# A change to a kernel

A Trainium2 kernel in Tile. Each change is traced through the code before it is run; then its result is given, and at the end why.

## The inputs

From the reference program:

~~~python
D_MODEL = 1024
BATCH = 1
SEQ = 1024
DEPTH = 1
DEC_BATCH = 8
DEC_SEQ = 8
PAST_LEN = 4096
PAGE_SIZE = 128
N_HEADS = 16
N_KV_HEADS = 4
HEAD_DIM = 64
Q_PER_KV = N_HEADS // N_KV_HEADS
ATTN_WIDTH = N_HEADS * HEAD_DIM
KV_WIDTH = N_KV_HEADS * HEAD_DIM
WINDOW = 128
BLOCK = 128
SSM_WIDTH = D_MODEL // 2
SSM_GROUP = 16
SSM_GROUPS = SSM_WIDTH // SSM_GROUP
SSM_STATE = 64
DT_MIN = 1e-3
DT_MAX = 1e-1
D_FF = 2816
IN_WIDTH = ATTN_WIDTH + 2 * KV_WIDTH + SSM_WIDTH + 2 * D_MODEL
SPLIT_POINTS = (
    ATTN_WIDTH,
    ATTN_WIDTH + KV_WIDTH,
    ATTN_WIDTH + 2 * KV_WIDTH,
    ATTN_WIDTH + 2 * KV_WIDTH + SSM_WIDTH,
    ATTN_WIDTH + 2 * KV_WIDTH + SSM_WIDTH + D_MODEL,
)
RMS_EPS = 1e-6
NEG_BIG = -1e30
kernel_name = 'hybrid_swa_sink_s5_macaron_step'
~~~

The reference program's inputs, by name, type and shape:

~~~text
x_prompt: float32 [1, 1024, 1024]
x_sample: float32 [8, 8, 1024]
cache_k_win: float32 [1, 8, 128, 4, 64]
cache_v_win: float32 [1, 8, 128, 4, 64]
state_ssm_re: float32 [1, 8, 32, 64]
state_ssm_im: float32 [1, 8, 32, 64]
ffn_a_norm: float32 [1, 1024]
ffn_a_gate: float32 [1, 1024, 2816]
ffn_a_up: float32 [1, 1024, 2816]
ffn_a_down: float32 [1, 2816, 1024]
mix_norm: float32 [1, 1024]
w_in: float32 [1, 1024, 4096]
attn_sinks: float32 [1, 16]
ssm_lambda_re: float32 [1, 32, 64]
ssm_lambda_im: float32 [1, 32, 64]
ssm_log_dt: float32 [1, 32]
ssm_b_re: float32 [1, 32, 64, 16]
ssm_b_im: float32 [1, 32, 64, 16]
ssm_c_re: float32 [1, 32, 16, 64]
ssm_c_im: float32 [1, 32, 16, 64]
ssm_d: float32 [1, 512]
glu_a: float32 [1, 512, 1024]
glu_b: float32 [1, 512, 1024]
w_out: float32 [1, 1024, 1024]
ffn_b_norm: float32 [1, 1024]
ffn_b_gate: float32 [1, 1024, 2816]
ffn_b_up: float32 [1, 1024, 2816]
ffn_b_down: float32 [1, 2816, 1024]
final_norm: float32 [1024]
~~~

## The kernel

This version passes the check below. Parts that the changes do not touch are left out, as marked.

~~~python
import math
from contextlib import ExitStack
import concourse.bass as bass
import concourse.tile as tile
from concourse import mybir
F32 = mybir.dt.float32
F32R = mybir.dt.float32r
AF = mybir.ActivationFunctionType
# ... lines 9 to 15 stand in the diff
NG = 32
PI2 = 2.0 * math.pi
C14 = round(PI2 * 2 ** 14) / 2 ** 14
MAG = 1.5 * 2 ** 23
# ... lines 20 to 26 left out
C_ID, C_SW, C_IO, C_SG, C_NS, C_PM, C_N1 = 0, 128, 256, 384, 385, 386, 388
M_P, M_SC, M_SN, M_SEL, C_N2 = 0, 384, 512, 1024, 1088
NEG = -8e30
def constants():
    import numpy as np
    p = np.arange(128)
    c1 = np.zeros((128, C_N1), np.float32)
# ... lines 34 to 51 left out
    return c1, c2
class Kern:
    def __init__(s, ctx, tc, a, o):
        s.ctx, s.tc, s.nc, s.a, s.o = ctx, tc, tc.nc, a, o
        E = ctx.enter_context
        s.cst = E(tc.tile_pool(name="cst", bufs=1))
        s.per = E(tc.tile_pool(name="per", bufs=1))
# ... lines 59 to 64 stand in the diff
        s.np, s.poprate = 0.0, 1.0
        s.rate = 0.0
        s.acc = 0.0
    def bank(s, tag, name):
        return s.psum.tile([128, 512], F32, tag=tag, bufs={"d": 3, "a": 2, "b": 2, "m": 1}[tag], name=name)
    def B(s, shape, name, dt=F32R):
        return s.per.tile(shape, dt, tag="B", bufs=NB, name=name)
    def t(s, name, n=408):
        return s.per.tile([128, n], F32, tag="t", bufs=6, name=name)
    def sm(s, shape, name, dt=F32):
        return s.per.tile(shape, dt, tag="s", bufs=5, name=name)
    def small(s, shape, name, bufs=1):
        return s.per.tile(shape, F32, tag="sm_" + name, bufs=bufs, name=name)
    def dr(s, shape, name):
        return s.dram.tile(shape, F32, name=name)
# ... lines 80 to 91 stand in the diff
    def pop(s, n=1):
        for _ in range(n):
            if s.pending:
                s.pending.pop(0)()
    def flush(s):
        while s.pending:
            s.pending.pop(0)()
    def tiles_of(s, c):
        n = CH[c][1]
        return [(i, min(128, n - i * 128)) for i in range((n + 127) // 128)]
    def consts(s):
        nc = s.nc
        s.c1 = s.cst.tile([128, C_N1], F32, name="c1")
        nc.scalar.dma_start(s.c1[:, C_ID:C_ID + 128], s.a["c1"][:, C_ID:C_ID + 128])
        one = s.cst.tile([128, 1], F32, name="one")
        nc.vector.memset(one, 0.0)
        nc.scalar.activation(one, one, AF.Silu)
        s.id = s.c1[:, C_ID:C_ID + 128]
        s.sgn = s.c1[:, C_SG:C_SG + 1]
        s.gains = s.cst.tile([128, 4, KC], F32, name="gains")
        for i, n in enumerate(("ffn_a_norm", "mix_norm", "ffn_b_norm", "final_norm")):
# ... lines 113 to 129 stand in the diff
        for i, m in s.tiles_of(c):
            s.nc.tensor.transpose(ps[:, i * 128:i * 128 + m], r[:m, i:i + 1].to_broadcast([m, 128]), s.id[:m, :m])
# ... lines 132 to 229 stand in the diff
        if m == 0:
            s.sq[c] = s.t(f"sqsum{ph}_{c}")
            nc.scalar.activation(s.sq[c][:, :n], s.x[m][:, o:o + n], AF.Square)
            return
        t = s.t(f"sqt{ph}_{c}_{m}")
        nc.scalar.activation(t[:, :n], s.x[m][:, o:o + n], AF.Square)
        s.sq_flush()
        s.sqp = c, n, t
    def sq_flush(s):
        if s.sqp:
# ... lines 240 to 246 stand in the diff
        def one():
            ps = s.bank("m", f"ssp{ph}_{c}")
            for i, m in s.tiles_of(c):
                nc.tensor.matmul(ps[:m, i:i + 1], sq[:, i * 128:i * 128 + m], s.ones, start=True, stop=True)
            ms = s.small([128, 3], "ms", 2)
            for i, m in s.tiles_of(c):
                if m < 128:
                    nc.vector.memset(ms[:, i:i + 1], 1.0)
                nc.vector.tensor_scalar(ms[:m, i:i + 1], ps[:m, i:i + 1], 1.0 / D, 1e-6, op0=OP.mult, op1=OP.add)
            st["r"] = s.rstd_of(c, ms, ph)
        def two():
            st["rbc"] = s.spread(c, st["r"], ph)
        def h(k):
# ... lines 260 to 333 stand in the diff
            s.makeh(c)
    def d_unit(s, ph, js, last=None):
        nc = s.nc
        stt = {}
        class U:
            st = stt
            def load(u):
                st = u.st
                for j in js:
# ... lines 343 to 352 stand in the diff
                o, n = CH[c]
                u.n = getattr(u, "n", 0) + 1
# ... lines 355 to 361 stand in the diff
                    order = [(0, 0), (0, 1), (1, 0), (1, 1), (0, 2), (1, 2)] + [(m, c) for m in range(2, KC) for c in range(3)]
                    for i, (m, c) in enumerate(order):
                        yield from u.one(m, c)
                        if i % 2:
                            yield
                    return
                for c in range(3):
                    for m in range(KC):
                        yield from u.one(m, c)
                        s.sq_add(c, m, last[0])
                        yield
                    s.sq_flush()
                    s.pending += s.norm_steps(c, *last)
        return U()
    def last_unit(s, ph, js):
        nc = s.nc
        V, A, TE = nc.vector, nc.scalar, nc.tensor
        u = s.d_unit(ph, js)
        st = u.st
        xt, rs = {}, {}
        def main():
# ... lines 383 to 394 left out
            for i in range(9):
# ... lines 396 to 399 left out
                two = s.small([128, 2], "ssq2", 2)
# ... lines 401 to 413 left out
        def rstd(i, m, two):
            ms, rs[i] = s.small([128, 1], "msf", 2), s.small([128, 1], "rf", 2)
            V.tensor_add(ms[:m], two[:m, 0:1], two[:m, 1:2])
            V.tensor_scalar(ms[:m], ms[:m], 1.0 / D, 1e-6, op0=OP.mult, op1=OP.add)
            nc.gpsimd.tensor_tensor(rs[i][:m], ms[:m], s.mhalf[:m, 0:1], op=OP.pow)
# ... lines 419 to 426 left out
        u.main = main
        return u
    def ssm_setup(s):
        nc, a = s.nc, s.a
        V, A = nc.vector, nc.scalar
# ... lines 432 to 435 left out
        free = list(range(34))
        def P():
# ... lines 438 to 462 left out
        ps = s.bank("m", "lamT")
# ... lines 464 to 476 left out
        for _ in range(4):
            yield
        V.scalar_tensor_tensor(c, ldt, ECORR, p0, op0=OP.mult, op1=OP.mult)
# ... lines 480 to 483 left out
        p1 = P()
        nc.gpsimd.tensor_tensor(p1, e, ld, op=OP.pow)
# ... lines 486 to 497 left out
        hf, z, s2, c2, sn, cs = P(), P(), P(), P(), P(), P()
        V.tensor_scalar(hf, r, 0.5, None, op0=OP.mult)
# ... lines 500 to 506 left out
        V.scalar_tensor_tensor(s2, s2, 1.0, hf, op0=OP.add, op1=OP.mult)
        V.tensor_scalar(c2, c2, 1.0, None, op0=OP.add)
        V.scalar_tensor_tensor(sn, s2, 2.0, c2, op0=OP.mult, op1=OP.mult)
# ... lines 510 to 512 left out
        V.tensor_scalar(t8, ang, 8.0, None, op0=OP.mult)
        p8, q8 = turns(t8)
        yield
        V.tensor_scalar(rhi, p8, M14, None, op0=OP.add)
        V.tensor_scalar(rhi, rhi, M14, None, op0=OP.subtract)
# ... lines 518 to 520 left out
        V.scalar_tensor_tensor(c, ld, ECORR, p1, op0=OP.mult, op1=OP.mult)
# ... lines 522 to 535 left out
        den, rd, nr, fr, fi, t1, t2 = hf, z, s2, c2, sn, cs, ang
# ... lines 537 to 541 left out
        V.tensor_scalar(nr, ar, 1.0, None, op0=OP.subtract)
# ... lines 543 to 553 left out
        def bc(x, n):
            return x.unsqueeze(1).to_broadcast([128, n, 32])
# ... lines 556 to 569 left out
        sg, ns = s.sgn, s.c1[:, C_NS:C_NS + 1]
        V.tensor_copy(s.keep[:, 1, :], AR[:, 8, :])
        V.tensor_scalar(s.keep[:, 2, :], AI[:, 8, :], sg, None, op0=OP.mult)
        V.tensor_scalar(EI, EI, sg, None, op0=OP.mult)
        V.tensor_scalar(AR, AR, ns, None, op0=OP.mult)
# ... lines 575 to 577 left out
        for q in range(8):
# ... lines 579 to 591 left out
            S, W = s.sm([128, 4, 8, 16], f"S{q}"), s.sm([128, 4, 8, 16], f"W{q}")
# ... lines 593 to 607 left out
            C, W = s.sm([128, 4, 9, 16], f"C{q}"), s.sm([128, 4, 9, 16], f"W2{q}")
# ... lines 609 to 668 left out
        s.U = []
# ... lines 670 to 690 left out
        ps = s.bank("m", "h0T")
# ... lines 692 to 699 left out
    def tab_load(s, i):
        g, n = s.batches[i]
        t1, t2, t3 = (s.B([128, n, w], f"tab{x}_{i}", F32) for x, w in ((1, 320), (2, 256), (3, 256)))
# ... lines 703 to 705 left out
    def ssm_core(s):
        nc = s.nc
        V, A = nc.vector, nc.scalar
        s.yd = s.dr([128, NG, 136], "yd")
        batches, tabs, load = s.batches, s.tabs, s.tab_load
        st = {}
        def u(g):
            return s.U[g // 8][:, g % 8, :]
        def front(i):
            g, n = batches[i]
            t1, _, t3 = tabs[i]
# ... lines 717 to 736 left out
            p1, p2 = s.sm([128, n, 137], f"p1_{i}"), s.sm([128, n, 128], f"p2_{i}")
# ... lines 738 to 744 left out
        def back(i):
            g, n = batches[i]
            t1, t2, _ = tabs[i]
            p1, p2 = st[i]
# ... lines 749 to 759 left out
        for _ in range(10):
# ... lines 761 to 775 left out
        V = nc.vector
        f = s.fend
        ps = s.bank("m", "endp")
# ... lines 779 to 794 left out
        ps = s.bank("m", "ends_p")
# ... lines 796 to 803 left out
    def u_unit(s, ms):
        nc = s.nc
        st = {}
        class U:
            def load(u):
                for m in ms:
                    s.wtile(s.a["w_in"][0, :, 1536 + m * 128:1664 + m * 128], f"wu{m}", st, m)
            def prep(u):
                for m in ms:
                    s.wsplit(st, m, [128, KC, 128], f"wu{m}")
# ... lines 814 to 820 stand in the diff
                            nc.sync.dma_start(s.xd[k], s.x[k])
                    for m in ms:
                        ps = s.bank("d", f"psu_{m}_{c}")
                        yield from s.mm3(ps[:, :n], s.hops(st[m], c))
                        if c == 0:
                            ur[m] = s.B([128, 8, 136], f"ur{m}", F32)
                        dst = ur[m].rearrange("p s b -> p b s")
                        np_ = n if c < 2 else 256
                        nc.scalar.activation(dst[:, 8 + o // 8:8 + (o + np_) // 8, :], ps[:, :np_].rearrange("p (b s) -> p b s", s=8), AF.Copy)
# ... lines 830 to 840 left out
    def kv_unit(s):
        nc = s.nc
        st = {}
        class U:
            def load(u):
                for q in range(4):
                    r = s.B([128, 2, 512], f"rkv{q}", F32)
                    nc.sync.dma_start(r, s.a["w_in"][0, q * 256:(q + 1) * 256, 1024:1536].rearrange("(k p) f -> p k f", p=128))
                    st[q] = r
            def prep(u):
                for q in range(4):
                    s.wsplit(st, q, [128, 2, 512], f"wkv{q}")
                    yield
            def main(u):
# ... lines 855 to 868 left out
                for j, n in enumerate(("cache_k_win", "cache_v_win")):
                    nc.sync.dma_start(s.o[4 + j][0, :, 0:120], s.a[n][0, :, 8:128])
        return U()
    def col_unit(s, col, name, evac, end=None):
        st = {}
        class U:
            def load(u):
                s.wtile(s.a["w_in"][0, :, col:col + 128], name, st, 0)
            def prep(u):
# ... lines 878 to 884 stand in the diff
                    yield
                if end:
                    end()
        return U()
# ... lines 889 to 895 left out
    def ga_unit(s, f):
        def evac(c, o, n, ps):
            A = s.nc.scalar
# ... lines 899 to 903 left out
    def q_unit(s, f):
        g, pair = divmod(f, 2)
        def evac(c, o, n, ps):
            A, V = s.nc.scalar, s.nc.vector
            if c == 0:
                s.Q[f] = s.B([128, D], f"qe{f}"), s.B([128, D], f"qo{f}")
            E, O = s.Q[f]
# ... lines 911 to 952 left out
    def attn_period(s, g):
        nc = s.nc
        V, A, TE = nc.vector, nc.scalar, nc.tensor
# ... lines 956 to 964 left out
        for i in range(8):
            sm = s.B([128, 4, 256], f"sm{g}_{i}", F32)
            mx, nm, es, sm4 = (s.small([128, 4], n, 3) for n in ("mx", "nm", "es", "sum4"))
# ... lines 968 to 1023 left out
    def attn_late(s, g, i, sm):
        nc = s.nc
        V, A, TE = nc.vector, nc.scalar, nc.tensor
# ... lines 1027 to 1065 left out
        for _ in range(3):
# ... lines 1067 to 1086 left out
    def attn_sample(s):
        nc, a = s.nc, s.a
        V, A, TE = nc.vector, nc.scalar, nc.tensor
        kn, kc = s.kn, s.kc
        vn, KN = kn[0:64, 512:768], kn[:, 768:1024].rearrange("p (g k) -> p g k", g=4)
        KT, P, PT, Z = {}, {}, {}, {}
        at = s.sm([128, 8, 8, 8], "sat")
# ... lines 1094 to 1101 left out
        def score(b):
# ... lines 1103 to 1108 left out
            mx, mn, nm, es, sm1 = (s.small([128, 1], n, 3) for n in ("smx", "smn", "snm", "ses", "ssum"))
# ... lines 1110 to 1115 left out
        def norm(b):
            p, sm1, es = P[b]
# ... lines 1118 to 1142 left out
        ps = s.bank("b", "knT")
# ... lines 1144 to 1173 left out
    def y_split(s):
        s.yh, s.yl = [], []
        for k in range(4):
            y = s.yr[k].rearrange("p t b -> p b t")
            hi, lo = s.B([128, T], f"yh{k}"), s.B([128, T], f"yl{k}")
# ... lines 1179 to 1185 left out
    def glu_unit(s, m):
        nc = s.nc
        V, A = nc.vector, nc.scalar
        st = {}
        class U:
            def load(u):
                r = s.B([128, 2, 4, 128], f"rglu{m}", F32)
                for i, n in enumerate(("glu_a", "glu_b")):
                    nc.sync.dma_start(r[:, i], s.a[n][0, :, m * 128:(m + 1) * 128].rearrange("(k p) f -> p k f", p=128))
                st[0] = r
                st["ts"], st["m1"] = s.B([128, T], f"tsl{m}", F32), s.B([128, T], f"m1l{m}", F32)
                nc.sync.dma_start(st["ts"], s.tsd[m])
                nc.sync.dma_start(st["m1"], s.m1d[m])
            def prep(u):
                s.wsplit(st, 0, [128, 2, 4, 128], f"wglu{m}")
                g3 = st["m1"][:, D:T].rearrange("p (b t) -> p b t", t=8)
                V.scalar_tensor_tensor(g3, g3, 1.0, s.sat[:, :, m, :], op0=OP.add, op1=OP.mult)
# ... lines 1203 to 1209 stand in the diff
                        yield from s.mm3(ps[:, :n], [(wh[:, i, k, :], wl[:, i, k, :], s.yh[k][:, o:o + n], s.yl[k][:, o:o + n]) for k in range(4)], 6)
                        if i:
                            A.activation(r[:, :n], ps[:, :n], AF.Tanh, scale=0.5)
                        yield
# ... lines 1214 to 1225 stand in the diff
        class U:
            def load(u):
                for m in ms:
                    s.wtile(s.a["w_out"][0, :, m * 128:(m + 1) * 128], f"wo{m}", st, m)
            def prep(u):
                for m in ms:
# ... lines 1232 to 1248 stand in the diff
        while s.np >= 1.0:
            s.np -= 1.0
            s.pop()
        if s.side is not None:
            s.acc += s.rate
            while s.acc >= 1.0:
                s.acc -= 1.0
                if next(s.side, "end") == "end":
                    s.side = None
                    break
    def drain_side(s):
        if s.side is not None:
# ... lines 1261 to 1288 stand in the diff
            if hasattr(u, "end"):
# ... lines 1290 to 1303 stand in the diff
        main = u.main
        def run():
            before()
            yield from main()
        u.main = run
    if after:
        u.end = after
    return u
# ... lines 1312 to 1321 stand in the diff
    s.makeh = makeh
    def side(gen, rate):
        def f():
            s.drain_side()
# ... lines 1326 to 1340 stand in the diff
    gs = [s.gs_unit(m) for m in range(KC)]
    units += gs[:3]
    q = [s.q_unit(f) for f in range(KC)]
    ga = [s.ga_unit(f) for f in range(KC)]
# ... lines 1345 to 1348 left out
    at(q[0], before=attn_begin)
    units += q[:2]
    for g in range(4):
        def period(g=g):
# ... lines 1353 to 1360 left out
            yield from s.y_split()
        blk = [ga[2 * g], ga[2 * g + 1]] + (q[2 * g + 2:2 * g + 4] if g < 3 else gs[3:])
        at(blk[0], before=side(period, 0.8 if g < 3 else 1.3))
        units += blk
    def merge_begin():
        s.drain_side()
    glu = [s.glu_unit(m) for m in range(KC)]
    at(glu[0], before=merge_begin)
# ... lines 1369 to 1391 stand in the diff
        'ssm_lambda_re', 'ssm_lambda_im', 'ssm_log_dt', 'ssm_b_re', 'ssm_b_im', 'ssm_c_re', 'ssm_c_im',
        'ssm_d', 'glu_a', 'glu_b', 'w_out', 'ffn_b_norm', 'ffn_b_gate', 'ffn_b_up', 'ffn_b_down', 'final_norm']
_OUTS = [(1, 1024, 1024), (8, 8, 1024), (1, 1, 128, 4, 64), (1, 1, 128, 4, 64), (1, 8, 128, 4, 64), (1, 8, 128, 4, 64),
         (1, 1, 32, 64), (1, 1, 32, 64), (1, 8, 32, 64), (1, 8, 32, 64)]
def kernel(**inputs):
    import numpy as _np
    import concourse.bacc as _bacc
    from concourse.bass_utils import run_bass_kernel_spmd as _run
    nc = _bacc.Bacc("TRN2", target_bir_lowering=False, num_devices=1)
    c1, c2 = constants()
# ... lines 1402 to 1406 left out
    for i, shape in enumerate(_OUTS):
        outs.append(nc.dram_tensor(f"out_{i}_dram", shape, F32, kind="ExternalOutput").ap())
# ... lines 1409 to 1412 left out
~~~

## The check

Each version is built for the chip and then run in the instruction-level simulator with its race detector on. The run must end, and the outputs must be finite and agree with the reference within bounds. A version can fail by a data race, a semaphore race, a deadlock, NaN or inf, wrong values, a read of memory that it has not written, or a refusal by the build. The simulator fills memory that was never written with NaN and refuses most reads of bytes that still belong to an earlier tile. Tile gives a tile its slot at its first write; tiles of one tag take their slots in the order in which the code first writes them, while other ready work may be reordered; a deadlock over slots is found when the kernel is built. The race detector takes semaphore waits and drains, with what follows from them, as order. Queue order serves between TensorE's matmuls and transposes, except in the row-tile case below; on another engine it does not order a compute instruction's write after an earlier compute instruction's read, whatever the distance. It also counts as data races, when nothing orders them, two engines on one PSUM bank and 32-partition quadrant, reads included; two matmuls from different row tiles of one tiling mode into one bank and quadrant; and two Pool instructions in which different Q7 cores both read or both write the same 16 partitions, the cores being counted from each operand's start partition. A wait on an engine's compute instruction covers its earlier compute instructions. Most reads of SBUF or PSUM bytes last written under another tensor's name are refused, padding included.

## Change 1, to the kernel above

~~~diff
--- before.py
+++ after.py
@@ -9,7 +9,10 @@
 OP = mybir.AluOpType
 D = 1024
 KC = 8
-CH = ((0, 384), (384, 384), (768, 320))
+QC = 272
+HC = 2 * QC
+CH = {0: (0, 384), 1: (384, 384), 2: (768, 320), 10: (0, QC), 11: (QC, QC), 12: (2 * QC, QC), 13: (3 * QC, QC)}
+CP, CQ = (0, 1, 2), (10, 11, 12, 13)
 NFF = 22
 T = 1088
 NB = 43
@@ -59,6 +62,7 @@
         s.psum = E(tc.tile_pool(name="psum", bufs=1, space=bass.MemoryType.PSUM))
         s.dram = E(tc.tile_pool(name="dram", bufs=1, space=bass.MemoryType.DRAM))
         E(tc.manual_schedule())
+        s.hh, s.hl = {}, {}
         s.pending = []
         s.sq, s.sqp = {}, None
         s.side = None
@@ -80,12 +84,12 @@
     def split(s, raw, hi, lo, eng=None):
         s.nc.scalar.activation(hi, raw, AF.Copy)
         (eng or s.nc.vector).tensor_sub(lo, raw, hi.bitcast(F32))
-    def mm3(s, ps, ops, every=8):
+    def mm3(s, ps, ops, every=8, more=False):
         n = 3 * len(ops)
         i = 0
         for wh, wl, xh, xl in ops:
             for w, x in ((wh, xh), (wh, xl), (wl, xh)):
-                s.nc.tensor.matmul(ps, w, x, start=i == 0, stop=i == n - 1)
+                s.nc.tensor.matmul(ps, w, x, start=i == 0 and not more, stop=i == n - 1, skip_group_check=more)
                 i += 1
                 if i % every == 0 and i < n:
                     yield
@@ -113,17 +117,13 @@
             g = s.a[n] if n == "final_norm" else s.a[n][0]
             with nc.allow_non_contiguous_dma(reason="one gain per feature"):
                 nc.gpsimd.dma_start(s.gains[:, i, :], g.rearrange("(k p) -> p k", p=128))
-        s.mhalf = s.cst.tile([128, 3], F32, name="mhalf")
+        s.mhalf = s.cst.tile([128, 5], F32, name="mhalf")
         nc.vector.memset(s.mhalf, -0.5)
         s.ones = s.cst.tile([128, 1], F32, name="ones")
         nc.vector.memset(s.ones, 1.0)
-        s.x = [s.B([128, T], f"x{k}", F32) for k in range(KC)]
-    def htiles(s, ph):
-        s.hh = [s.B([128, T], f"hh{k}_{ph}") for k in range(KC)]
-        s.hl = [s.B([128, T], f"hl{k}_{ph}") for k in range(KC)]
     def rstd_of(s, c, ms, ph):
         r = s.small([128, 3], "rstd", 2)
-        s.nc.gpsimd.tensor_tensor(r, ms, s.mhalf, op=OP.pow)
+        s.nc.gpsimd.tensor_tensor(r, ms, s.mhalf[:, 0:3], op=OP.pow)
         return r
     def spread(s, c, r, ph):
         ps = s.bank("m", f"rbc{ph}_{c}")
@@ -132,98 +132,160 @@
         return ps
     def h_of(s, c, k, rbc, g, eng=None):
         o, n = CH[c]
+        if k not in s.hh:
+            s.hh[k], s.hl[k] = s.B([128, T], f"hh{k}"), s.B([128, T], f"hl{k}")
         t = s.t(f"hraw{g}_{c}_{k}")
         s.nc.vector.scalar_tensor_tensor(t[:, :n], s.x[k][:, o:o + n], s.gains[:, g, k:k + 1], rbc[:, :n], op0=OP.mult, op1=OP.mult)
         s.split(t[:, :n], s.hh[k][:, o:o + n], s.hl[k][:, o:o + n], eng or s.nc.gpsimd)
-    def load_x(s, c):
-        nc = s.nc
-        for i in range(3 * c, 3 * c + 3):
+    def hsplit(s, sub, op, raw, eng):
+        hi, lo = s.B([128, 4, QC], f"{op}h{sub}"), s.B([128, 4, QC], f"{op}l{sub}")
+        s.split(raw, hi, lo, eng)
+        s.hop[sub, op] = hi, lo
+    def hop_steps(s, sub, R):
+        V, P = s.nc.vector, s.nc.gpsimd
+        t = {}
+        def sum(n, a, b, into, eng):
+            def f():
+                x = s.B([128, 4, QC], f"{n}raw{sub}", F32) if into is None else R[into]
+                eng.tensor_sub(x, get(a), get(b))
+                t[n] = x
+            return f
+        def get(k):
+            return t[k] if k in t else R[k]
+        def h(n, k, eng=V):
+            return lambda: s.hsplit(sub, n, get(k), eng)
+        return [h("b11", (0, 0)), sum("t1", (1, 0), (0, 0), None, V), sum("t2", (1, 1), "t1", None, V), h("t2", "t2"), h("t1", "t1"),
+                sum("t3", (1, 1), (1, 0), (1, 0), P), h("b21", (0, 1)), h("t3", "t3"), sum("t4", (0, 1), "t2", (0, 1), P),
+                h("b22", (1, 1)), h("t4", "t4")]
+    def need_op(s, sub, op):
+        while (sub, op) not in s.hop:
+            s.pop()
+        return s.hop[sub, op]
+    def quarters(s, sub):
+        return {(e, i): s.B([128, 4, QC], f"raw{e}{i}_{sub}", F32) for e in range(2) for i in range(2)}
+    def normed(s, c):
+        sub, e = divmod(c - 10, 2)
+        o = CH[c][0]
+        if e == 0:
+            s.R = s.quarters(sub)
+        R = s.R
+        def raw(k, rbc):
+            s.nc.vector.scalar_tensor_tensor(R[e, k // 4][:, k % 4, :], s.x[k][:, o:o + QC], s.gains[:, 2, k:k + 1], rbc[:, :QC], op0=OP.mult, op1=OP.mult)
+        s.pending += s.norm_steps(c, "o", 2, raw)
+        if e:
+            if sub:
+                def spill():
+                    s.x_spill()
+                    s.x = {}
+                s.pending.append(spill)
+            s.pending += s.hop_steps(sub, R)
+    def start(s, g):
+        nc = s.nc
+        V, A, TE = nc.vector, nc.scalar, nc.tensor
+        xt = {}
+        def load(i):
             m = 128 if i < 8 else 64
             t = s.B([128, D], f"xt{i}", F32)
             src = s.a["x_prompt"][0, i * 128:(i + 1) * 128, :] if i < 8 else s.a["x_sample"].rearrange("b t d -> (b t) d")
             nc.sync.dma_start(t[:m], src)
-            s.xt.append((t, m))
-    def start_first(s, prep):
-        nc = s.nc
-        V, A = nc.vector, nc.scalar
-        n = CH[0][1]
-        g = s.gains[:, 0]
-        ssq = s.small([128, 2, 3], "ssq", 2)
-        ps = [s.bank(t, f"xtr0_{k}") for k, t in enumerate("aabbmddd")]
+            xt[i] = t, m
+        for i in range(5):
+            load(i)
+        g.load()
+        for i in range(5, 9):
+            load(i)
+        nc.sync.dma_start(s.c1[:, C_SW:], s.a["c1"][:, C_SW:])
+        X = {(sub, q): s.B([128, 2, HC], f"x{sub}_{q}", F32) for sub in range(2) for q in range(4)}
+        rb = s.B([128, T], "rb", F32)
+        ssq = [s.small([128, 2, 5], f"ssq{i}") for i in range(2)]
+        ms = [s.small([128, 5], f"msx{i}") for i in range(2)]
+        rs = [s.small([128, 5], f"rsx{i}") for i in range(2)]
+        V.memset(ssq[1], 0.5)
         def stats(i):
-            t, _ = s.xt[i]
-            j1, j2 = s.sm([128, 512], f"junk0_{i}"), s.sm([128, 512], f"junka0_{i}")
-            V.scalar_tensor_tensor(j1, t[:, 0:512], 1.0, t[:, 0:512], op0=OP.mult, op1=OP.mult, accum_out=ssq[:, 0, i:i + 1])
-            A.activation(j2, t[:, 512:1024], AF.Square, accum_out=ssq[:, 1, i:i + 1])
-        def xc(k):
+            t, m = xt[i]
+            q, n = divmod(i, 5)
+            j1, j2 = s.sm([128, 512], f"junk{i}"), s.sm([128, 512], f"junka{i}")
+            V.scalar_tensor_tensor(j1[:m], t[:m, 0:512], 1.0, t[:m, 0:512], op0=OP.mult, op1=OP.mult, accum_out=ssq[q][:m, 0, n:n + 1])
+            A.activation(j2[:m], t[:m, 512:1024], AF.Square, accum_out=ssq[q][:m, 1, n:n + 1])
+        def rstd(q):
+            V.tensor_add(ms[q], ssq[q][:, 0, :], ssq[q][:, 1, :])
+            V.tensor_scalar(ms[q], ms[q], 1.0 / D, 1e-6, op0=OP.mult, op1=OP.add)
+            nc.gpsimd.tensor_tensor(rs[q], ms[q], s.mhalf, op=OP.pow)
+        def bc(ps, c, i):
+            q, n = divmod(i, 5)
+            m = xt[i][1]
+            TE.transpose(ps[:, c:c + m], rs[q][:m, n:n + 1].to_broadcast([m, 128]), s.id[:m, :m])
+        def tr(ps, c, i, k):
+            t, m = xt[i]
+            TE.transpose(ps[:, c:c + m], t[:m, k * 128:(k + 1) * 128], s.id[:m, :m])
+        def copy(k, out, ps):
             if k % 2:
-                V.tensor_copy(s.x[k][:, :n], ps[k][:, :n])
+                V.tensor_copy(out, ps)
             else:
-                A.activation(s.x[k][:, :n], ps[k][:, :n], AF.Copy)
-        def h(k):
-            A.activation(s.hh[k][:, :n], s.x[k][:, :n], AF.Copy, scale=g[:, k:k + 1])
-            V.scalar_tensor_tensor(s.hl[k][:, :n], s.x[k][:, :n], g[:, k:k + 1], s.hh[k][:, :n].bitcast(F32), op0=OP.mult, op1=OP.subtract)
-        for i in range(3):
+                A.activation(out, ps, AF.Copy)
+        def raw(sub, R, k, e=None):
+            o = sub * HC
+            for e in range(2):
+                V.scalar_tensor_tensor(R[e, k // 4][:, k % 4, :], X[sub, k // 2][:, k % 2, e * QC:(e + 1) * QC], s.gains[:, 0, k:k + 1],
+                                       rb[:, o + e * QC:o + (e + 1) * QC], op0=OP.mult, op1=OP.mult)
+        def spill(sub, q):
+            nc.sync.dma_start(s.xd[2 * q:2 * q + 2, :, sub * HC:(sub + 1) * HC].rearrange("k p t -> p k t"), X[sub, q])
+        ps = [s.bank(t, f"xtr0_{k}") for k, t in enumerate("aabbdddm")]
+        for i in range(4):
             for k in range(KC):
-                nc.tensor.transpose(ps[k][:, i * 128:(i + 1) * 128], s.xt[i][0][:, k * 128:(k + 1) * 128], s.id)
-        for i in range(3):
+                tr(ps[k], i * 128, i, k)
             stats(i)
-        ms = s.small([128, 3], "ms", 2)
-        V.tensor_add(ms, ssq[:, 0, :], ssq[:, 1, :])
-        V.tensor_scalar(ms, ms, 1.0 / D, 1e-6, op0=OP.mult, op1=OP.add)
-        rs = s.rstd_of(0, ms, "s")
-        for k in range(0, KC, 2):
-            xc(k)
-            xc(k + 1)
-            h(k)
-            if k == 0:
-                next(prep)
-            h(k + 1)
+        stats(4)
+        rstd(0)
+        for k in range(KC):
+            copy(k, X[0, k // 2][:, k % 2, 0:512], ps[k])
+        p4 = [s.bank(t, f"xtr4_{h}") for h, t in enumerate("aa")]
+        for h in range(2):
+            for k in range(4):
+                tr(p4[h], k * 128, 4, 4 * h + k)
+        rp = [s.bank("b", f"rbp{i}") for i in range(2)]
+        for i in range(4):
+            bc(rp[0], i * 128, i)
+        bc(rp[1], 0, 4)
+        A.activation(rb[:, 0:512], rp[0], AF.Copy)
+        A.activation(rb[:, 512:640], rp[1][:, 0:128], AF.Copy)
+        for k in range(KC):
+            x = p4[k // 4][:, (k % 4) * 128:(k % 4) * 128 + 128]
+            copy(k, X[0, k // 2][:, k % 2, 512:HC], x[:, 0:32])
+            copy(k, X[1, k // 2][:, k % 2, 0:96], x[:, 32:128])
+        prep = g.prep()
         next(prep)
-        s.hready = 1
-        def spread():
-            rb = s.spread(0, rs, "s")
-            s.rbc0 = s.sm([128, n], "rbc0")
-            A.activation(s.rbc0, rb[:, :n], AF.Copy)
-        return [spread], [lambda: next(prep)] * 2
-    def start_steps(s, c):
-        nc = s.nc
-        V, A = nc.vector, nc.scalar
-        o, n = CH[c]
-        st = {}
-        def stats(i, m):
-            if "ssq" not in st:
-                st["ssq"] = s.small([128, 2, 3], "ssq", 2)
-                if n < 384:
-                    V.memset(st["ssq"], 0.5)
-            t, _ = s.xt[3 * c + i]
-            x, y = t[:m, 0:512], t[:m, 512:1024]
-            j1, j2 = s.sm([128, 512], f"junk{c}_{i}"), s.sm([128, 512], f"junka{c}_{i}")
-            A.activation(j2[:m], y, AF.Square, accum_out=st["ssq"][:m, 1, i:i + 1])
-            V.scalar_tensor_tensor(j1[:m], x, 1.0, x, op0=OP.mult, op1=OP.mult, accum_out=st["ssq"][:m, 0, i:i + 1])
-        def rstd():
-            ms = s.small([128, 3], "ms", 2)
-            V.tensor_add(ms, st["ssq"][:, 0, :], st["ssq"][:, 1, :])
-            V.tensor_scalar(ms, ms, 1.0 / D, 1e-6, op0=OP.mult, op1=OP.add)
-            st["r"] = s.rstd_of(c, ms, "s")
-        def tr(k):
-            ps = s.bank("d", f"xtr{c}_{k}")
-            for i, m in s.tiles_of(c):
-                t, _ = s.xt[3 * c + i]
-                nc.tensor.transpose(ps[:, i * 128:i * 128 + m], t[:m, k * 128:(k + 1) * 128], s.id[:m, :m])
-            A.activation(s.x[k][:, o:o + n], ps[:, :n], AF.Copy)
-        def spread():
-            st["rbc"] = s.spread(c, st["r"], "s")
-        def h(k):
-            s.h_of(c, k, st["rbc"], 0)
-            if k == KC - 1:
-                s.hready = c + 1
-        S = [lambda i=i, m=m: stats(i, m) for i, m in s.tiles_of(c)] + [rstd]
-        Tr = [lambda k=k: tr(k) for k in range(KC)]
-        out = []
-        for i in range(KC):
-            out += S[i:i + 1] + Tr[i:i + 1]
-        return out + [spread] + [lambda k=k: h(k) for k in range(KC)]
+        R = s.quarters(0)
+        for k in range(KC):
+            raw(0, R, k)
+        st = s.hop_steps(0, R)
+        for f in st:
+            f()
+            next(prep, None)
+        for _ in prep:
+            pass
+        for q in range(4):
+            spill(0, q)
+        def tr1(k):
+            b = s.bank("b", f"xtr1_{k}")
+            for i in range(5, 9):
+                tr(b, (i - 5) * 128, i, k)
+            copy(k, X[1, k // 2][:, k % 2, 96:HC], b[:, 0:448])
+        def bc1():
+            b = s.bank("m", "rbp2")
+            for i in range(5, 9):
+                bc(b, (i - 5) * 128, i)
+            A.activation(rb[:, 640:T], b[:, 0:448], AF.Copy)
+        R1 = {}
+        s.pending += [lambda i=i: stats(i) for i in range(5, 9)] + [lambda: rstd(1)] + [lambda k=k: tr1(k) for k in range(4)]
+        s.pending += [bc1, lambda: R1.update(s.quarters(1))]
+        for k in range(KC):
+            if k >= 4:
+                s.pending.append(lambda k=k: tr1(k))
+            s.pending.append(lambda k=k: raw(1, R1, k) if k < 4 else None)
+        s.pending += [lambda k=k: raw(1, R1, k) for k in range(4, KC)]
+        s.pending += [lambda q=q: spill(1, q) for q in range(4)]
+        s.pending += s.hop_steps(1, R1)
     def sq_add(s, c, m, ph):
         nc = s.nc
         o, n = CH[c]
@@ -240,7 +302,7 @@
             c, n, t = s.sqp
             s.nc.vector.tensor_add(s.sq[c][:, :n], s.sq[c][:, :n], t[:, :n])
             s.sqp = None
-    def norm_steps(s, c, ph, g):
+    def norm_steps(s, c, ph, g, raw=None):
         nc = s.nc
         st = {}
         sq = s.sq[c]
@@ -260,74 +322,172 @@
             s.h_of(c, k, st["rbc"], g)
             if k == KC - 1:
                 s.hready = c + 1
-        return [lambda: None] * 3 + [one] + [lambda: None] * 2 + [two] + [lambda k=k: h(k) for k in range(KC)]
+        pre = [lambda: None] * 3 + [one] + [lambda: None] * 2 + [two]
+        if raw:
+            return pre + [lambda k=k: raw(k, st["rbc"]) for k in range(KC)]
+        return pre + [lambda k=k: h(k) for k in range(KC)]
     def wtile(s, src, name, st, key):
         r = s.B([128, KC, 128], "r" + name, F32)
         s.nc.sync.dma_start(r, src.rearrange("(k p) f -> p k f", p=128))
         st[key] = r
-    def wsplit(s, st, key, shape, name):
+    def wsplit(s, st, key, shape, name, eng=None):
         hi, lo = s.B(shape, name + "h"), s.B(shape, name + "l")
-        s.split(st[key], hi, lo)
+        s.split(st[key], hi, lo, eng)
         st[key] = hi, lo
     def hops(s, w, c, w2=None):
         o, n = CH[c]
         h, l = w
         return [(h[:, k, :], l[:, k, :], s.hh[k][:, o:o + n], s.hl[k][:, o:o + n]) for k in range(KC)]
-    def gu_unit(s, ph, j):
-        nc = s.nc
-        st = {}
+    def g_stage(s, ph):
+        nc = s.nc
+        V, A, P = nc.vector, nc.scalar, nc.gpsimd
+        units = [[(j, h)] for h in range(2) for j in range(2)] + [[(j, 0), (j, 1)] for j in range(2, NFF - 2)]
+        units += [[(j, h)] for h in range(2) for j in range(NFF - 2, NFF)]
+        N = len(units)
+        raw, ops, st, hid = {}, {}, {}, {}
+        LEAD = 3
+        steps = []
+        for n in range(N):
+            steps += [("P1", n)] + ([("D", n - 1)] if n else []) + [(k, n) for k in ("P6", "P5", "P27")]
+        steps.append(("D", N - 1))
+        made = {"P1": ("a11",), "D": ("a22", "s4"), "P6": ("s2",), "P5": ("s1",), "P27": ("s3", "a12")}
+        def load(n):
+            if n >= N:
+                return
+            j = units[n][0][0]
+            st_ = {}
+            for w in ("gate", "up"):
+                s.wtile(s.a[f"ffn_{ph}_{w}"][0, :, j * 128:(j + 1) * 128], f"{w}{ph}{j}_{n}", st_, w)
+            raw[n] = st_["gate"], st_["up"]
+        def sums(kind, n):
+            g, u = raw[n][:2]
+            if kind == "P6":
+                s1 = s.sm([128, 4, 128], f"s1{ph}{n}")
+                P.tensor_add(s1, u[:, 0:4], u[:, 4:8])
+                P.tensor_sub(u[:, 0:4], g[:, 0:4], u[:, 0:4])
+                P.tensor_sub(g[:, 0:4], s1, g[:, 0:4])
+                raw[n] = g, u, s1
+            if kind == "D":
+                P.tensor_sub(g[:, 4:8], g[:, 4:8], g[:, 0:4])
+        def source(name, n):
+            g, u = raw[n][:2]
+            return {"a11": g[:, 0:4], "s2": g[:, 0:4], "a12": g[:, 4:8], "s4": g[:, 4:8], "s3": u[:, 0:4], "a22": u[:, 4:8],
+                    "s1": raw[n][2] if len(raw[n]) > 2 else None}[name]
+        def tasks(i):
+            out = []
+            if 0 <= i < len(steps):
+                k2, n2 = steps[i]
+                for name in made[k2]:
+                    def hi(name=name, n=n2):
+                        w = s.B([128, 2, 4, 128], f"{name}{ph}{n}")
+                        A.activation(w[:, 0], source(name, n), AF.Copy)
+                        ops[n, name] = w
+                    def lo(name=name, n=n2):
+                        w = ops[n, name]
+                        V.tensor_sub(w[:, 1], source(name, n), w[:, 0].bitcast(F32))
+                    out += [hi, lo]
+            if i + 1 < len(steps):
+                kind, n = steps[i + 1]
+                if kind in ("P6", "D"):
+                    out.append(lambda: sums(kind, n))
+            return out
+        def prod(ps, n, a, sub, b, more):
+            w = ops[n, a]
+            bh, bl = s.need_op(sub, b)
+            yield from s.mm3(ps[:, :QC], [(w[:, 0, k, :], w[:, 1, k, :], bh[:, k, :], bl[:, k, :]) for k in range(4)], 6, more)
+        def half(j, sub):
+            if j not in hid:
+                hid[j] = s.B([128, T], f"hid{ph}{j}", F32)
+            o = sub * HC
+            return hid[j][:, o:o + QC], hid[j][:, o + QC:o + HC]
+        def p1(n, e):
+            j, sub = units[n][e]
+            x = s.bank("ab"[n % 2], f"X{ph}{j}_{sub}")
+            h1, h2 = half(j, sub)
+            st[n, e] = d = {"X": x, "h1": h1, "h2": h2}
+            yield from prod(x, n, "a11", sub, "b11", False)
+            A.activation(h1, x[:, :QC], AF.Copy)
+            yield
+        def p6(n, e):
+            j, sub = units[n][e]
+            d = st[n, e]
+            yield from prod(d["X"], n, "s2", sub, "t2", True)
+            d["u"] = s.t(f"u{ph}{j}_{sub}")[:, :QC]
+            A.activation(d["u"], d["X"][:, :QC], AF.Copy)
+            yield
+        def p5(n, e):
+            j, sub = units[n][e]
+            d = st[n, e]
+            d["V"] = s.bank("d", f"V{ph}{j}_{sub}")
+            yield from prod(d["V"], n, "s1", sub, "t1", False)
+            yield
+        def p2(n, e):
+            j, sub = units[n][e]
+            d = st[n, e]
+            y = s.bank("d", f"Y{ph}{j}_{sub}")
+            yield from prod(y, n, "a12", sub, "b21", False)
+            V.tensor_add(d["h1"], d["h1"], y[:, :QC])
+            A.activation(d["h1"], d["h1"], AF.Silu)
+            yield
+        def p7(n, e):
+            j, sub = units[n][e]
+            d = st[n, e]
+            yield from prod(d["X"], n, "s3", sub, "t3", True)
+            A.activation(d["h2"], d["V"][:, :QC], AF.Copy)
+            V.tensor_add(d["h2"], d["h2"], d["X"][:, :QC])
+            yield
+        def p4(n, e):
+            j, sub = units[n][e]
+            d = st[n, e]
+            yield from prod(d["X"], n, "a22", sub, "t4", True)
+            V.tensor_mul(d["h1"], d["h1"], d["X"][:, :QC])
+            yield
+        def p3(n, e):
+            j, sub = units[n][e]
+            d = st[n, e]
+            yield from prod(d["V"], n, "s4", sub, "b22", True)
+            V.tensor_add(d["u"], d["u"], d["V"][:, :QC])
+            A.activation(d["u"], d["u"], AF.Silu)
+            P.tensor_mul(d["h2"], d["h2"], d["u"])
+            o = sub * HC
+            nc.sync.dma_start(s.hd[j, :, o:o + HC], hid[j][:, o:o + HC])
+            yield
         class U:
+            long = True
             def load(u):
-                for w in ("gate", "up"):
-                    s.wtile(s.a[f"ffn_{ph}_{w}"][0, :, j * 128:(j + 1) * 128], f"{w}{ph}{j}", st, w)
+                load(0)
             def prep(u):
-                for w in ("gate", "up"):
-                    s.wsplit(st, w, [128, KC, 128], f"{w}{ph}{j}")
-                    yield
-            def chunk(u, c):
-                o, n = CH[c]
-                if c == 0:
-                    s.hid[j] = s.B([128, T], f"hidh{ph}{j}"), s.B([128, T], f"hidl{ph}{j}")
-                hi, lo = s.hid[j]
-                pg = s.bank("a", f"psg{ph}{j}_{c}")
-                yield from s.mm3(pg[:, :n], s.hops(st["gate"], c))
-                sg = s.t(f"sg{ph}{j}_{c}")
-                raw = ph == "a" and c == 0 and j < 2
-                if raw:
-                    nc.vector.tensor_mul(sg[:, :n], pg[:, :n], s.rbc0)
-                    pg = sg
-                nc.scalar.activation(sg[:, :n], pg[:, :n], AF.Silu)
-                yield
-                pu = s.bank("b", f"psu{ph}{j}_{c}")
-                yield from s.mm3(pu[:, :n], s.hops(st["up"], c))
-                if raw:
-                    nc.vector.tensor_mul(sg[:, :n], sg[:, :n], s.rbc0)
-                nc.vector.tensor_mul(sg[:, :n], sg[:, :n], pu[:, :n])
-                s.split(sg[:, :n], hi[:, o:o + n], lo[:, o:o + n])
-                yield
+                for i in range(-1, LEAD):
+                    for f in tasks(i):
+                        f()
+                        yield
             def main(u):
-                for c in range(3):
-                    if j == 0:
-                        s.need_h(c)
-                    yield from u.chunk(c)
-        return U()
-    def gu_pair(s, ph, j0, before=None):
-        us = [s.gu_unit(ph, j0), s.gu_unit(ph, j0 + 1)]
-        class U:
-            pair = us
-            def load(u):
-                for v in us:
-                    v.load()
-            def prep(u):
-                for v in us:
-                    yield from v.prep()
-            def main(u):
-                for c in range(3):
-                    s.need_h(c)
-                    for v in us:
-                        yield from v.chunk(c)
-                    if ph == "a" and c == 0:
-                        s.pending += [lambda k=k: s.h_of(0, k, s.rbc0, 0) for k in range(KC)]
+                s.hop_live = True
+                for i, (kind, n) in enumerate(steps):
+                    if kind == "P1":
+                        load(n + 1)
+                    es = range(len(units[n]))
+                    if kind in ("P1", "P6", "P5"):
+                        parts = [{"P1": p1, "P6": p6, "P5": p5}[kind](n, e) for e in es]
+                    elif kind == "P27":
+                        parts = [p2(n, 0), p7(n, 0)] + ([p7(n, 1), p2(n, 1)] if len(es) > 1 else [])
+                    else:
+                        parts = [f(n, e) for e in es for f in (p4, p3)]
+                    fs = tasks(i + LEAD)
+                    total = 2 * len(parts)
+                    done = 0
+                    for p in parts:
+                        for _ in p:
+                            done += 1
+                            while fs and len(fs) > (total - done) * 2:
+                                fs.pop(0)()
+                            if fs:
+                                fs.pop(0)()
+                            yield "open" if n >= N - 1 else None
+                    for f in fs:
+                        f()
+                s.hop = {}
+        s.hop = {}
         return U()
     def need_h(s, c):
         if s.hready < c + 1:
@@ -343,10 +503,18 @@
                     r = s.B([128, D], f"rdown{ph}{j}", F32)
                     nc.sync.dma_start(r, s.a[f"ffn_{ph}_down"][0, j * 128:(j + 1) * 128, :])
                     st[j] = r
+                    r = s.B([128, T], f"rhid{ph}{j}", F32)
+                    nc.sync.dma_start(r, s.hd[j])
+                    s.hid[j] = r
             def prep(u):
                 st = u.st
+                eng = s.nc.gpsimd if ph == "a" else s.nc.vector
                 for j in js:
-                    s.wsplit(st, j, [128, D], f"dn{ph}{j}")
+                    hi, lo = s.B([128, T], f"hidh{ph}{j}"), s.B([128, T], f"hidl{ph}{j}")
+                    s.split(s.hid[j], hi, lo, eng)
+                    s.hid[j] = hi, lo
+                    yield
+                    s.wsplit(st, j, [128, D], f"dn{ph}{j}", eng)
                     yield
             def one(u, m, c):
                 st = u.st
@@ -355,7 +523,7 @@
                 ps = s.bank("ddadb"[u.n % 5], f"psd{ph}{js[0]}_{m}_{c}")
                 yield from s.mm3(ps[:, :n], [(st[j][0][:, m * 128:(m + 1) * 128], st[j][1][:, m * 128:(m + 1) * 128],
                                               s.hid[j][0][:, o:o + n], s.hid[j][1][:, o:o + n]) for j in js])
-                xs = s.x[m][:, o:o + n]
+                xs = s.need_x(m)[:, o:o + n]
                 nc.vector.scalar_tensor_tensor(xs, ps[:, :n], 0.5, xs, op0=OP.mult, op1=OP.add)
             def main(u):
                 if last is None:
@@ -814,7 +982,7 @@
                     yield
             def main(u):
                 ur = {}
-                for c, (o, n) in enumerate(CH):
+                for c, (o, n) in ((c, CH[c]) for c in CP):
                     s.need_h(c)
                     if ms[-1] == 3:
                         for k in range(3 * c, min(3 * c + 3, KC)):
@@ -878,7 +1046,7 @@
                 s.wsplit(st, 0, [128, KC, 128], name)
                 yield
             def main(u):
-                for c, (o, n) in enumerate(CH):
+                for c, (o, n) in ((c, CH[c]) for c in CP):
                     ps = s.bank("d", f"ps{name}_{c}")
                     yield from s.mm3(ps[:, :n], s.hops(st[0], c))
                     evac(c, o, n, ps)
@@ -1203,7 +1371,11 @@
                 yield
             def main(u):
                 wh, wl = st[0]
-                for c, (o, n) in enumerate(CH):
+                if m % 2 == 0:
+                    for i in range(2):
+                        s.mh[i, m // 2] = tuple(s.B([128, 2, HC], f"m{p}{i}_{m}") for p in "hl")
+                for c in CQ:
+                    o, n = CH[c]
                     pb, pa = s.bank("b", f"glb{m}_{c}"), s.bank("a", f"gla{m}_{c}")
                     r = s.t(f"glr{m}_{c}")
                     for i, ps in ((1, pb), (0, pa)):
@@ -1214,12 +1386,25 @@
                     V.scalar_tensor_tensor(r[:, :n], r[:, :n], 1.0, pa[:, :n], op0=OP.add, op1=OP.mult)
                     V.scalar_tensor_tensor(r[:, :n], st["ts"][:, o:o + n], 1.0, r[:, :n], op0=OP.add, op1=OP.mult)
                     V.scalar_tensor_tensor(r[:, :n], r[:, :n], 0.5, st["m1"][:, o:o + n], op0=OP.mult, op1=OP.add)
-                    s.split(r[:, :n], s.hh[m][:, o:o + n], s.hl[m][:, o:o + n])
+                    s.split(r[:, :n], *s.merged(m, c))
         return U()
+    def merged(s, m, c):
+        o = (c - 10) % 2 * QC
+        return [t[:, m % 2, o:o + QC] for t in s.mh[(c - 10) // 2, m // 2]]
     def x_reload(s):
-        s.x = [s.B([128, T], f"xr{k}", F32) for k in range(KC)]
         for k in range(KC):
-            s.nc.sync.dma_start(s.x[k], s.xd[k])
+            s.x_load(k)
+    def x_load(s, k):
+        s.x[k] = s.B([128, T], f"xr{k}", F32)
+        s.nc.sync.dma_start(s.x[k], s.xd[k])
+    def need_x(s, k):
+        for i in range(min(k + 4, KC)):
+            if i not in s.x:
+                s.x_load(i)
+        return s.x[k]
+    def x_spill(s):
+        for k in range(KC):
+            s.nc.sync.dma_start(s.xd[k], s.x[k])
     def wo_unit(s, ms, last=None):
         nc = s.nc
         st = {}
@@ -1232,17 +1417,19 @@
                     s.wsplit(st, m, [128, KC, 128], f"wo{m}")
                     yield
             def main(u):
-                for c, (o, n) in enumerate(CH):
+                for c in CQ:
+                    o, n = CH[c]
                     for m in ms:
                         ps = s.bank("d", f"pso{m}_{c}")
-                        yield from s.mm3(ps[:, :n], s.hops(st[m], c))
+                        wh, wl = st[m]
+                        yield from s.mm3(ps[:, :n], [(wh[:, k, :], wl[:, k, :], *s.merged(k, c)) for k in range(KC)])
                         xs = s.x[m][:, o:o + n]
                         nc.vector.scalar_tensor_tensor(xs, ps[:, :n], 0.5, xs, op0=OP.mult, op1=OP.add)
                         s.sq_add(c, m, "o")
                         yield
                     s.sq_flush()
                     if last:
-                        s.pending += s.norm_steps(c, *last)
+                        last(c)
         return U()
     def tick(s):
         s.np += s.poprate
@@ -1261,28 +1448,27 @@
             for _ in s.side:
                 pass
             s.side = None
-    def run_units(s, units, late=0):
+    def run_units(s, units):
         units = list(units)
         N = len(units)
-        if not late:
-            units[0].load()
-            units[1].load()
-        if not late:
-            for _ in units[0].prep():
-                pass
+        loaded = set()
+        def load(i):
+            if i < N and i not in loaded:
+                loaded.add(i)
+                units[i].load()
         for i, u in enumerate(units):
-            if i + 2 < N and not (late and i == 0):
-                units[i + 2].load()
-            p = units[i + 1].prep() if i + 1 < N else iter(())
-            for step, _ in enumerate(u.main()):
-                if late and i == 0:
-                    if step == late:
-                        units[1].load()
-                        units[2].load()
-                    if step >= late + 4:
+            free = not getattr(u, "long", False)
+            p = None
+            for step, tok in enumerate(u.main()):
+                free = free or tok == "open"
+                if free:
+                    if p is None:
+                        load(i + 1)
+                        if not any(getattr(v, "long", False) for v in units[i:i + 2]):
+                            load(i + 2)
+                        p = units[i + 1].prep() if i + 1 < N else iter(())
+                    elif step >= 2:
                         next(p, None)
-                elif step >= 2:
-                    next(p, None)
                 s.tick()
             for _ in p:
                 pass
@@ -1290,14 +1476,11 @@
                 u.end()
     def ffn_units(s, ph, last):
         s.hid = {}
-        out = [s.gu_pair(ph, 0), s.d_unit(ph, (0, 1))]
-        for j in range(2, NFF - 6, 2):
-            out += [s.gu_unit(ph, j), s.gu_unit(ph, j + 1), s.d_unit(ph, (j, j + 1))]
-        out += [s.gu_unit(ph, j) for j in range(NFF - 6, NFF - 3)]
-        out.append(s.d_unit(ph, tuple(range(NFF - 6, NFF - 3))))
-        out += [s.gu_unit(ph, j) for j in range(NFF - 3, NFF)]
-        js = tuple(range(NFF - 3, NFF))
-        out.append(s.d_unit(ph, js, last) if last else s.last_unit(ph, js))
+        cuts = (0, 2, 5, 8, 11, 14, 17, 19, 22)
+        out = [s.g_stage(ph)]
+        js = [tuple(range(a, b)) for a, b in zip(cuts, cuts[1:])]
+        out += [s.d_unit(ph, j) for j in js[:-1]]
+        out.append(s.d_unit(ph, js[-1], last) if last else s.last_unit(ph, js[-1]))
         return out
 def at(u, before=None, after=None):
     if before:
@@ -1312,10 +1495,11 @@
 def body(ctx, tc, a, o):
     s = Kern(ctx, tc, a, o)
     s.consts()
-    s.htiles("a")
     s.ud, s.xd, s.kvd = s.dr([512, 8, 136], "ud"), s.dr([KC, 128, T], "xd"), s.dr([T, 512], "kvd")
     s.tsd, s.m1d = s.dr([KC, 128, T], "tsd"), s.dr([KC, 128, T], "m1d")
+    s.hd = s.dr([NFF, 128, T], "hd")
     s.hready = 0
+    s.x, s.mh = {}, {}
     def makeh(c):
         while s.hready < c + 1:
             s.pop()
@@ -1326,15 +1510,12 @@
             s.side, s.rate, s.acc = gen(), rate, 0.0
         return f
     units = s.ffn_units("a", ("f", 1))
-    at(units[1], before=side(s.ssm_setup, 0.55))
+    at(units[1], before=side(s.ssm_setup, 1.6))
     def mix_begin():
         s.hready = 0
         s.poprate = 0.75
         s.drain_side()
     at(units[-1], before=mix_begin)
-    def start_done():
-        s.poprate = 1.0
-    at(units[1], after=start_done)
     def mix_first():
         s.poprate = 2.0
     units += [at(s.u_unit((0, 1)), before=mix_first), s.u_unit((2, 3)), at(s.kv_unit(), before=side(s.ssm_core, 1.1))]
@@ -1369,23 +1550,10 @@
     at(glu[6], before=s.x_reload)
     units += glu
     units += [s.wo_unit((m,)) for m in range(5)]
-    def ffnb_begin():
-        s.hready = 0
-    units.append(at(s.wo_unit((5, 6, 7), ("o", 2)), before=ffnb_begin))
+    units.append(s.wo_unit((5, 6, 7), s.normed))
     units += s.ffn_units("b", None)
-    s.xt = []
-    s.load_x(0)
-    units[0].pair[0].load()
-    s.load_x(1)
-    units[0].pair[1].load()
-    s.load_x(2)
-    tc.nc.sync.dma_start(s.c1[:, C_SW:], a["c1"][:, C_SW:])
-    prep = units[0].prep()
-    first, rest = s.start_first(prep)
-    one = s.start_steps(1)
-    s.pending += first + one[:3] + rest[:1] + one[3:8] + rest[1:] + one[8:] + s.start_steps(2)
-    s.poprate = 2.0
-    s.run_units(units, late=24)
+    s.start(units[0])
+    s.run_units(units)
     s.flush()
 _INS = ['x_prompt', 'x_sample', 'cache_k_win', 'cache_v_win', 'state_ssm_re', 'state_ssm_im',
         'ffn_a_norm', 'ffn_a_gate', 'ffn_a_up', 'ffn_a_down', 'mix_norm', 'w_in', 'attn_sinks',
~~~

### Trace

1. Hunks in order.
 - `CH` becomes a dict with chunks 0–2 and four 272-wide chunks 10–13.
 - `s.hh, s.hl` become dicts filled in `h_of`; `mm3` gains `more`; `mhalf` becomes [128, 5].
 - New: `hsplit`, `hop_steps`, `need_op`, `quarters`, `normed` and a rewritten `start` (tags B, s, and banks a, b, d, m).
 - `norm_steps` gains `raw`; `gu_unit` is replaced by `g_stage` (banks X in a/b, V and Y in d, DRAM `hd`).
 - `d_unit` reloads the hidden rows from `hd` and fetches x through `need_x`.
 - `glu_unit` and `wo_unit` use `s.mh` tiles; `x_spill` and `x_load` are added; `run_units` handles a `long` unit; `body` is rewired.

2. Algebra. `hop_steps` keys are (column half, k half), so B11=(0,0), B12=(1,0), B21=(0,1), B22=(1,1). It makes t1=B12−B11, t2=B22−t1, t3=B22−B12 and t4=B21−t2. `h("b21", (0, 1))` precedes the overwrite of (0,1) by t4, and t1 is formed before t3 overwrites (1,0). `sums` gives s1=A21+A22, then S3=A11−A21 in `u[:, 0:4]`, then S2=s1−A11 in `g[:, 0:4]`, and later S4=A12−S2. The products give C11=P1+P2, C12=(P1+P6)+(P5+P3), C21=P1+P6+P7+P4 and C22=P5+(P1+P6+P7). The sign of t4 matches the plus in p4. Gate is row 1 and up is row 2, so h1=silu(C11)·C21 and h2=C22·silu(C12), as SwiGLU needs.

3. Are operands split before their raw bytes are overwritten? Steps run P1(0), P6(0), P5(0), P27(0), P1(1), D(0), P6(1). `tasks(0)` splits a11 and then runs sums P6(0). `tasks(3)` splits s3 and a12, and `tasks(4)` then runs sums D(0). For a middle n, P1(n) has index 5n−1 and loads n+1; a11(n+1) is split at step 5n+1, after that load. At the end, `load(n)` returns for n ≥ N. `prep` covers tasks −1 to 2, and `main` starts at `tasks(0 + LEAD)`. Nothing is skipped or repeated.

4. Accumulation in PSUM. P1 writes X with `start=True`; ACT copies X to h1; P6 then uses `start=i == 0 and not more`, hence False. The Trainium skill's PSUM page says a matmul without the first flag adds where the bit is set, that only TensorE changes bits, and that a synchronised read in mid-group is allowed. Could another group clear X's bits? Every PSUM tile is a whole bank, so a start elsewhere cannot reach it. V likewise: P5 starts, p7 reads, p3 adds. Each VectorE instruction here has one PSUM input, and the GpSimd ones have only SBUF operands.

5. PSUM slots. X uses "ab"[n%2]; a double unit takes both buffers. P1(n+1) takes the other tag and D(n) ends X(n) before P1(n+2). In d, V0 and V1 live until D, leaving one buffer for Y. Parts run p2(0), p7(0), p7(1), p2(1), so Y1 takes the slot Y0 freed. `tr1` also uses b, while n=1 holds one b buffer. Could it meet a double unit? n=2 has sub 1, and its `need_op(1, "b11")` pops past every `tr1`; doubles start at n=4.

6. `start` coverage. xt 0–3 fill columns 0–511 of X[0]; xt4 gives 32 columns to X[0] and 96 to X[1]; xt 5–8 give 448 columns from 96 on, to 544. `rb` is written at 0:512, 512:640 and 640:1088. `ssq[0]` receives all five columns; `ssq[1]` is memset to 0.5, so column 4 and the short tile are defined. R1 is filled by its `update` before any `raw(1, …)`, and `hop_steps(1, R1)` reads it lazily. `raw` for k ≥ 4 follows all `tr1`, and the spills follow every raw.

7. Does `need_op` spin for ever? `s.hop = {}` is set while units are built, before `s.start`, and again at the end of phase a. Phase b's hops are made by `normed`, queued in the last `wo_unit`, after that. `normed(13)` queues the `spill` after its raws; setting `s.x = {}` therefore follows all reads of x. The hop steps follow, so every key appears. `need_x` later reloads x from `xd`, behind the spill in code order.

8. Tag B, 43 slots, phase a. While sub 1 is prepared: hop0 14, weights 4, operands at most 6 over four consecutive steps (2+1+2+1), hid 2, xt5–8 4, X[1] 4, rb 1, R1 4, together 39. Spills then free X[1], xt and rb. Hop1 with its remaining quarters peaks near 14, giving 14+14+4+6+2=40. At the "open" point n=N−1: units N−2 and N−1 are both sub 1, and D(N−3) came before, so hop0's 14 are free for the down unit's loads and splits.

9. Tag B, phase b. VectorE works in order, so a raw write waiting for a slot ahead of a `wo` evacuation could close a cycle. During c=13: x 8, sub-1 `mh` 8, three split weights 6, gate and up 2, prepared operands 3 make 27. Hop0 adds 14 and R1 only its e=0 quarters, 2, since `normed(13)` is queued after the loop. The total is 43, exactly fitting whatever the pop rate. The transient in `hop_steps` (15 with one quarter still held) gives 42. Afterwards weights and `mh` are free: x 8, hop0 14, weights 4, operands 6, hid 2, R1 4 make 38, and x leaves before hop1 starts.

10. Other B moments. Down units of three: x 8, current 12, next 12, loads 6, about one in transit: 39. The last unit of phase a: x 8, hh 16, operands 12, u weights 6: 42. What `ssm_setup` takes of B is in left-out lines. Around `glu[6]`: x 8, mh 16, y 8, own 4, next 5, one `wo` tile: 42.

11. Tag t has six buffers. Four `sq[c]` now live through `wo_unit`. `sq_add` writes a new sqt before `sq_flush` uses the previous one, so the worst is 4+2=6, reached only in the three-m unit. It fits; `raw` takes no t tile, unlike `h_of`.

12. DRAM and legality. `hd[j]` receives both halves, each after its two quarters are written; a down unit loads it later in code, and Tile tracks the DRAM tile. Units 20 and 21 finish last, and their load comes in the last down unit. `hi` and `lo` are written as F32R by ACT and by VectorE or GpSimd. The partial tile of chunks 10–13 has m=16, with `memset` covering the rest of `ms`; transposes and matmuls start at partition 0.

13. SBUF growth. The new small tiles (ssq0/1, msx, rsx) add a few hundred bytes at most, less the old `ssq`. The total cannot be formed, since many allocations are left out; this stays a residual risk.

14. Forecast. No fault was found. The riskiest new access is the first write of R1's quarters during the last `wo` chunk, closed by `for c in CQ` queuing `normed(13)` only after its matmuls, which holds the count to 43. Remaining doubt lies in space, unseen B use and rounding of the Strassen sums. A pass is expected.

Verdict before the run: it passes the check (chance of passing: 73 in 100).

### Result

The version passed the check. It also gave the right result on a Trainium2 chip.

## Why change 1 passed

A near version deadlocked:

~~~text
DeadlockException: Deadlock detected!
Tile t1l1_17106 (needed by I-17108, InstTensorTensor from kernel.py::86) is waiting for a slot of tag 'B' of pool 'per' (bufs=43); all of that tag's slots are held by b11h0_16781, b11h1_17077, b11l0_16782, b11l1_17078, b21h0_16832, b21l0_16833, b22h0_16861, b22l0_16862, hidb0_16942, hidb1_17068, raw01_1_16803, raw10_1_16804, raw11_1_16805, rdownb0_16471, rdownb1_16475, rgateb0_2_17063, rgateb1_1_16937, rhidb0_16473, rhidb1_16477, rupb0_2_17065, rupb1_1_16939, s3b1_17103, t1h0_16819, t1h1_17105, t1l0_16820, t1raw1_17081, t2h0_16815, t2h1_17093, t2l0_16816, t2l1_17094, t2raw1_17091, t3h0_16847,  [cut]
[cut]
~~~

From that version to this one:

~~~diff
--- before.py
+++ after.py
@@ -174,5 +174,4 @@
         s.pending += s.norm_steps(c, "o", 2, raw)
         if e:
-            s.pending += s.hop_steps(sub, R)
             if sub:
                 def spill():
@@ -180,4 +179,5 @@
                     s.x = {}
                 s.pending.append(spill)
+            s.pending += s.hop_steps(sub, R)
     def start(s, g):
         nc = s.nc
@@ -376,8 +376,4 @@
         def tasks(i):
             out = []
-            if i + 1 < len(steps):
-                kind, n = steps[i + 1]
-                if kind in ("P6", "D"):
-                    out.append(lambda: sums(kind, n))
             if 0 <= i < len(steps):
                 k2, n2 = steps[i]
@@ -391,4 +387,8 @@
                         V.tensor_sub(w[:, 1], source(name, n), w[:, 0].bitcast(F32))
                     out += [hi, lo]
+            if i + 1 < len(steps):
+                kind, n = steps[i + 1]
+                if kind in ("P6", "D"):
+                    out.append(lambda: sums(kind, n))
             return out
         def prod(ps, n, a, sub, b, more):
@@ -1465,5 +1465,5 @@
                     if p is None:
                         load(i + 1)
-                        if not getattr(u, "long", False):
+                        if not any(getattr(v, "long", False) for v in units[i:i + 2]):
                             load(i + 2)
                         p = units[i + 1].prep() if i + 1 < N else iter(())
~~~

The near version ran out on tag B (43 slots) in phase b, while `hop_steps(1, R)` runs inside `g_stage`. Two changes keep this version within bounds there. `s.pending.append(spill)` now precedes `s.pending += s.hop_steps(sub, R)`, so the eight x tiles leave first. `not any(getattr(v, "long", False) for v in units[i:i + 2])` stops the last `wo_unit` from loading the down unit ahead of the long stage. The worst count is then 14 (hop0) + 15 (hop1 transient) + 4 weights + 6 operands + 2 hid = 41.

The message names the four tiles that the guard would have kept out; the eight that the late spill keeps fall in its cut part. `rdownb0`, `rdownb1`, `rhidb0` and `rhidb1`, with ids below `b11h0_16781`, hold four slots through the stage. 32 holders are printed; the cut 11 are likely `t3l0`, `t4h0`, `t4l0` and xr0 to xr7, since spill was still queued. `t1l1` found nothing free. By the same worst count, either line alone could still run out (45 or 49; not run).

The task-order hunk is a separate hazard: with `sums` first, a11 of unit 0 and a12 of the last unit would be split after being overwritten (wrong values, not run). The early `rhid` load would also precede phase b's writes of `hd`. The deciding rule, slots at first write in code order, comes from the stated check; the message names the waiting tile and the holders.

The trace in hindsight. Steps 7 and 9 decided it: spill precedes the hop steps, and "x leaves before hop1 starts". Step 3 closed the split-before-overwrite order. One number is false: step 8's "Hop1 with its remaining quarters peaks near 14, giving 14+14+4+6+2=40"; the last split of t4 reaches 15 (as step 9 says), so 41, still under 43. Step 8 also credits the spills with freeing xt and rb; the spills read only X[1], and it is the last transposes and raws that free those two. Gap: no step tested the `units[i:i + 2]` guard, though step 9's 43 and 38 depend on no down-unit tiles being resident. Step 10 leaves `ssm_setup` to left-out lines and step 13 leaves the SBUF total open; the pass settles both for the build, and the correct chip run settles the rounding doubt.

To carry over. When a long stage shares one slot tag with its neighbours, count what prefetch of the unit after it would hold throughout, and whether queued work that releases tiles stands before queued work that takes them.
